# A change to a kernel

A Trainium2 kernel in raw Bass. Each change is traced through the code before it is run; then its result is given, and at the end why.

## The inputs

From the reference program:

~~~python
D_MODEL = 1024
BATCH = 1
SEQ = 256
DEPTH = 1
CHUNK = 64
D_CONV = 3 * D_MODEL // 4
CONV_WIDTH = 31
D_SSM = D_MODEL // 4
SSM_GROUP = 16
N_SSM_GROUPS = D_SSM // SSM_GROUP
SSM_STATE = 64
D_IN = 2 * D_CONV + D_SSM + 2 * D_MODEL
N_EXPERTS = 32
TOP_K = 4
D_FF_EXPERT = D_MODEL
SWIGLU_LIMIT = 7.0
SWIGLU_ALPHA = 1.702
MOE_BLOCK = 256
NORM_EPS = 1e-6
kernel_name = "hybrid_conformer_s5_moe_block"
_drawn_inputs = setup_inputs
def setup_inputs(seed: int = 0) -> dict:
    key = jax.random.key(seed)
    ks = jax.random.split(key, 32)
    f32 = jnp.float32
    L, D, G, P, H = DEPTH, D_MODEL, N_SSM_GROUPS, SSM_STATE, SSM_GROUP
    E, F = N_EXPERTS, D_FF_EXPERT
    def nrm(k, shape, scale):
        return jax.random.normal(k, shape, f32) * scale
    log_step = jax.random.uniform(ks[9], (L, G), f32, math.log(1e-3), math.log(1e-1))
    a_re = -0.5 + nrm(ks[7], (L, G, P), 0.01)
    a_im = math.pi * jnp.arange(P, dtype=f32)[None, None, :] + nrm(ks[8], (L, G, P), 0.01)
    return {
        "x": nrm(ks[0], (BATCH, SEQ, D), 1.0),
        "norm_mix_g": 1.0 + nrm(ks[1], (L, D), 0.05),
        "w_in": nrm(ks[2], (L, D, D_IN), D ** -0.5),
        "conv_w": nrm(ks[3], (L, CONV_WIDTH, D_CONV), CONV_WIDTH ** -0.5),
        "conv_b": nrm(ks[4], (L, D_CONV), 0.02),
        "conv_ln_g": 1.0 + nrm(ks[5], (L, D_CONV), 0.05),
        "conv_ln_b": nrm(ks[6], (L, D_CONV), 0.02),
        "w_conv_out": nrm(ks[10], (L, D_CONV, D), D_CONV ** -0.5),
        "ssm_a_re": a_re,
        "ssm_a_im": a_im,
        "ssm_log_step": log_step,
        "ssm_b_re": nrm(ks[11], (L, G, P, H), (2 * H) ** -0.5),
        "ssm_b_im": nrm(ks[12], (L, G, P, H), (2 * H) ** -0.5),
        "ssm_c_re": nrm(ks[13], (L, G, H, P), (2 * P) ** -0.5),
        "ssm_c_im": nrm(ks[14], (L, G, H, P), (2 * P) ** -0.5),
        "ssm_d": nrm(ks[15], (L, D_SSM), 1.0),
        "w_ssm_glu": nrm(ks[16], (L, D_SSM, D_SSM), D_SSM ** -0.5),
        "b_ssm_glu": nrm(ks[17], (L, D_SSM), 0.02),
        "w_ssm_out": nrm(ks[18], (L, D_SSM, D), D_SSM ** -0.5),
        "w_out": nrm(ks[19], (L, D, D), D ** -0.5),
        "norm_ffn_g": 1.0 + nrm(ks[20], (L, D), 0.05),
        "w_router": nrm(ks[21], (L, D, E), D ** -0.5),
        "b_router": nrm(ks[22], (L, E), 0.01),
        "w_gate_up": nrm(ks[23], (L, E, D, 2 * F), D ** -0.5),
        "b_gate_up": nrm(ks[24], (L, E, 2 * F), 0.02),
        "w_down": nrm(ks[25], (L, E, F, D), F ** -0.5),
        "b_down": nrm(ks[26], (L, E, D), 0.02),
        "norm_final_g": 1.0 + nrm(ks[27], (D,), 0.05),
    }
def setup_inputs(seed=0):
    import zlib
    import numpy as np
    out = dict(_drawn_inputs(seed))
    spreads = {}
    factors = {'conv_ln_b': 2.916,
     'ssm_a_re': 64.0,
     'b_ssm_glu': 7.726,
     'b_gate_up': 5.38,
     'b_down': 6.171,
     'ssm_a_im': 2.75,
     'ssm_b_re': 4.07,
     'ssm_b_im': 5.884,
     'ssm_c_re': 3.614,
     'ssm_c_im': 3.244}
    for name, (base, spread) in spreads.items():
        noise = np.random.default_rng([zlib.crc32(name.encode()), seed]).standard_normal(out[name].shape)
        drawn = base * np.exp(spread * noise) if base else spread * noise
        out[name] = __import__('jax').numpy.asarray(drawn.astype(out[name].dtype))
    for name, factor in factors.items():
        out[name] = (out[name] * factor).astype(out[name].dtype)
    return out
~~~

## The kernel

This version passes the check below. Parts that the changes do not touch are left out, as marked.

~~~python
import numpy as np
import concourse.bass as bass
from concourse import mybir
from contextlib import ExitStack
F32 = mybir.dt.float32
BF16 = mybir.dt.bfloat16
I32 = mybir.dt.int32
U32 = mybir.dt.uint32
ALU = mybir.AluOpType
ACT = mybir.ActivationFunctionType
AX = mybir.AxisListType
D = 1024
T = 256
TT = T // 128
KD = D // 128
DC = 768
KC = DC // 128
W = 31
DS = 256
G, P, H = 16, 64, 16
ST = G * P // 128
E = 32
TOPK = 4
FF = 1024
CAP = 64
MORE = T // CAP - 1
EPS = 1e-6
CH = 2048
SLOTS = 24
PER = 12
NCH = 15
WRING = 6
ORDER = [3, 0, 4, 1, 6, 5, 2] + list(range(7, 15))
TWO_PI = 6.283185307179586
C1 = 6.28125
C2 = float(np.float32(np.round((TWO_PI - C1) * 2 ** 20) / 2 ** 20))
C3 = float(TWO_PI - C1 - C2)
ROUND = 12582912.0
LEVELS = 8
BLOCK_STEPS = 15
AGAIN_STEPS = 6
MORE_STEPS = MORE * BLOCK_STEPS + AGAIN_STEPS
def build(nc, x, norm_mix_g, w_in, conv_w, conv_b, conv_ln_g, conv_ln_b, w_conv_out,
          ssm_a_re, ssm_a_im, ssm_log_step, ssm_b_re, ssm_b_im, ssm_c_re, ssm_c_im, ssm_d,
          w_ssm_glu, b_ssm_glu, w_ssm_out, w_out, norm_ffn_g, w_router, b_router,
          w_gate_up, b_gate_up, w_down, b_down, norm_final_g, out):
    with ExitStack() as ctx:
        def sb(name, shape, dt=F32):
            return ctx.enter_context(nc.sbuf_tensor(name, shape, dt))
        def sem(name):
            return ctx.enter_context(nc.semaphore(name))
        ring = sb("ring", [128, SLOTS * CH])
        def at(slot, n, off=0):
            return ring[:, slot * CH + off:slot * CH + off + n]
        def grid(ap, *dims):
            names = "abcd"[:len(dims)]
            sizes = {c: d for c, d in zip(names[1:], dims[1:])}
            return ap.rearrange(f"p ({' '.join(names)}) -> p {' '.join(names)}", **sizes)
        wconv = grid(at(6, 3 * CH), KC, D)
        wssm = grid(at(12, CH), 2, D)
        wout = grid(at(13, 4 * CH), KD, D)
        wglu = grid(at(22, 512, 1536), 2, DS)
        cosT, sinT = grid(at(9, CH), ST, T), grid(at(10, CH), ST, T)
        braw = grid(at(11, CH), 2, ST, 128)
        bu = [grid(at(11, 512, 512 * i), 2, T) for i in range(2)]
        wz = [grid(at(11, 512, 1024 + 512 * i), 2, T) for i in range(2)]
        ygelu, yglu = grid(at(11, 512), 2, T), grid(at(11, 512, 512), 2, T)
        xr = grid(at(17, CH), TT, D)
        gateC = grid(at(17, CH), KD, T)
        gateS = grid(at(18, CH), KD, T)
        tab_tmp = at(18, 1024), at(18, 1024, 1024)
        bias32 = ring[0:96, 16 * CH:17 * CH]
        bT = grid(at(19, CH), ST, 2, 128)
        cT = grid(at(20, CH), ST, 2, 128)
        PADT = T + W - 1
        vT = grid(at(21, KC * PADT), KC, PADT)
        silu = grid(at(21, KC * T), KC, T)
        conv = grid(at(22, KC * T), KC, T)
        craw = grid(at(23, CH), 2, ST, 128)
# ... lines 80 to 92 left out
        wrt = grid(at(19, KD * E, D), KD, E)
        bdown = ring[0:E, 20 * CH:20 * CH + D]
        tri, ones = at(20, 128, 1024), at(20, 128, 1152)
        rows = sb("rows", [128, TT, D])
        x_sb = rows
        area = sb("area", [128, 3584])
        hT = grid(area[:, 0:2048], KD, T)
        uT = grid(area[:, 2048:2560], 2, T)
        q_pool = grid(area[:, 2560:3072], 2, T)
        sig_a = grid(area[:, 3072:3584], 2, T)
        mean, rstdc = area[:, 3072:3328], area[:, 3328:3584]
        gc, sg, lc = area[:, 0:512], area[:, 512:1024], area[:, 1024:1536]
        actT = grid(area[:, 1536:2048], 4, 128)
        hrow, yrow = area[:, 2048:2560], area[:, 2560:3072]
        heT = grid(area[:, 3072:3584], 4, 128)
        ident = sb("ident", [128, 128])
        iota = sb("iota", [128, T], BF16)
        rank = sb("rank", [128, TT, E + 1])
        gate = sb("gate", [128, TT, E + 1])
        pick = sb("pick", [128, TT, CAP])
        spread = sb("spread", [128, TT, 2, CAP])
# ... lines 114 to 120 left out
        par = late[:, 0:54]
        taps = grid(late[:, 54:54 + KC * W], KC, W)
        mag = late[:, 240:248]
        par_rows = ring[0:54, 12 * CH:12 * CH + 128]
        tap_rows = at(22, DC)[0:W, :]
# ... lines 126 to 134 left out
        bank = [ctx.enter_context(nc.psum_tensor(f"bank{i}", [128, 512], F32)) for i in range(8)]
        p_ls, p_g, p_cb, p_lg, p_lb = par[:, 0:8], par[:, 8:16], par[:, 16:22], par[:, 22:28], par[:, 28:34]
        p_d, p_bg, p_re, p_im = par[:, 34:36], par[:, 36:38], par[:, 38:46], par[:, 46:54]
        log_steps = ring[0:ST, 12 * CH + 1018:12 * CH + 1020]
        ss, rstd, ss4 = sm[:, 0:2], sm[:, 2:4], sm[:, 4:8]
        top_sum, neg_top = sm[:, 8:10], sm[:, 10:12]
        dt8, th, lrdt, kk, rr, ra, den, t1, t2, fr, fi, pool_tmp = (at(12, ST, 900 + ST * n) for n in range(12))
        x_in = sem("x_in")
        par_in = sem("par_in")
        tap_in = sem("tap_in")
        ls_rows = sem("ls_rows")
        ssm_in = sem("ssm_in")
        c_in = sem("c_in")
        bias_in = sem("bias_in")
        glu_in = sem("glu_in")
        win_in = [sem(f"win_in{i}") for i in range(WRING)]
        wconv_in = sem("wconv_in")
        wssm_in = sem("wssm_in")
        wout_in = sem("wout_in")
        ffn_in = sem("ffn_in")
        down_in = sem("down_in")
        fin_in = sem("fin_in")
        slot_in = [sem(f"slot_in{i}") for i in range(SLOTS)]
        stored = sem("stored")
        dve_own = sem("dve_own")
        pool_own = sem("pool_own")
        act_own = sem("act_own")
        consts = sem("consts")
        params_pe = sem("params_pe")
        params_sb = sem("params_sb")
        x_sq = sem("x_sq")
        var_x = sem("var_x")
        std_x = sem("std_x")
        xr_ready = sem("xr_ready")
        xT_pe = sem("xT_pe")
        hT_ready = sem("hT_ready")
        act_dt = sem("act_dt")
        dve_th = sem("dve_th")
        act_mag = sem("act_mag")
        dve_rr = sem("dve_rr")
        act_sin = sem("act_sin")
# ... lines 176 to 180 left out
        win_pe = sem("win_pe")
# ... lines 182 to 194 left out
        conv_done = sem("conv_done")
# ... lines 196 to 251 left out
        block = ctx.enter_context(nc.Block())
        win_v = w_in[0].rearrange("(k p) n -> p k n", p=128)
        gu_v = w_gate_up[0].rearrange("e (k p) n -> e k p n", p=128)
        dn_v = w_down[0].rearrange("e (c k p) n -> e c p k n", k=2, p=128)
        @block.sync
        def _(sp):
            sp.dma_start(x_sb[:, :, :], x[0].rearrange("(t p) n -> p t n", p=128)).then_inc(x_in, 16)
            sp.dma_start(tap_rows, conv_w[0]).then_inc(tap_in, 16)
            for ri, src in enumerate((ssm_c_re, ssm_c_im)):
                sp.dma_start(cld[:, ri, :, :], src[0].rearrange("(c g) h p -> (g h) c p", c=2)).then_inc(c_in, 16)
            for ri, src in enumerate((ssm_b_re, ssm_b_im)):
                sp.dma_start(ssb[:, ri, :, :], src[0].rearrange("(t g) p h -> (g p) t h", g=2)).then_inc(ssm_in, 16)
            sp.wait_ge(par_in, 16 * 9)
            def load_win(c):
                if c >= WRING:
                    sp.wait_ge(win_pe, c - WRING + 1)
                sp.dma_start(grid(at(c % WRING, CH), KD, 256),
                             win_v[:, :, ORDER[c] * 256:ORDER[c] * 256 + 256]).then_inc(win_in[c % WRING], 16)
            for c in range(WRING):
                load_win(c)
            sp.dma_start(wglu, w_ssm_glu[0].rearrange("(k p) n -> p k n", p=128)).then_inc(glu_in, 16)
            for c in range(WRING, 9):
                load_win(c)
            for c in range(9, NCH):
                load_win(c)
            sp.dma_start(wconv, w_conv_out[0].rearrange("(k p) n -> p k n", p=128)).then_inc(wconv_in, 16)
            sp.wait_ge(biasb_ready, 1)
            sp.dma_start(wout, w_out[0].rearrange("(k p) n -> p k n", p=128)).then_inc(wout_in, 16)
            sp.wait_ge(tables, 1)
            sp.wait_ge(dve_f, 1)
            sp.dma_start(wssm, w_ssm_out[0].rearrange("(k p) n -> p k n", p=128)).then_inc(wssm_in, 16)
            def load(e, j, half):
                if j < KD:
                    src, dst = gu_v[e, j], at(half * PER + j, CH)
                else:
                    src, dst = dn_v[e, j - KD], grid(at(half * PER + j, CH), 2, D)
                sp.dma_start(dst, src).then_inc(slot_in[half * PER + j], 16)
            sp.wait_ge(bu_pe, ST)
            sp.dma_start(gffn, norm_ffn_g.to_broadcast([128, D])).then_inc(ffn_in, 16)
# ... lines 291 to 298 left out
            for j in (3, 4, 5, 0, 1, 2):
                sp.wait_ge(win_pe, NCH - WRING + (j - (NCH - WRING)) % WRING + 1)
                load(0, j, 0)
            sp.wait_ge(silu_ready, KC)
            load(1, 10, 1)
            sp.wait_ge(ssm_pe, 4)
# ... lines 305 to 339 left out
        def _(pool):
            own = [0]
            def link(ins):
                own[0] += 1
                ins.then_inc(pool_own, 1)
                pool.wait_ge(pool_own, own[0])
            g = nc.gpsimd
            link(g.memset(ident[:, :], 0.0))
            g.affine_select(out=ident[:, :], in_=ident[:, :], compare_op=ALU.not_equal, fill=1.0, base=0,
                            pattern=[[-1, 128]], channel_multiplier=1).then_inc(consts, 1)
            pool.wait_ge(par_in, 16 * 9)
            g.tensor_copy(par_rows[0:ST, :].rearrange("t (g p) -> t g p", g=2),
                          log_steps.unsqueeze(2).to_broadcast([ST, 2, P])).then_inc(ls_rows, 1)
            g.memset(vT[:, :, 0:W - 1], 0.0).then_inc(consts, 1)
            link(g.memset(gmask[:, 0, :], 1.0))
            link(g.affine_select(out=gmask[:, 0, :], in_=gmask[:, 0, :], compare_op=ALU.is_ge, fill=0.0, base=0,
                                 pattern=[[-H, 8]], channel_multiplier=1))
# ... lines 357 to 373 left out
            for s in range(3):
                link(g.affine_select(out=esel[:, :], in_=esel[:, :], compare_op=ALU.not_equal, fill=1.0,
                                     base=-E * s, pattern=[[-1, E + 1]], channel_multiplier=1))
            g.memset(esel[:, E:E + 1], 0.0).then_inc(consts, 1)
            g.iota(iota[:, :], pattern=[[1, T]], base=0, channel_multiplier=0,
                   allow_small_or_imprecise_dtypes=True).then_inc(consts, 1)
            link(g.memset(braw[:, :, :, :], 0.0))
            pool.wait_ge(dve_f, 1)
# ... lines 382 to 392 left out
            for k in range(LEVELS):
                L = 1 << k
# ... lines 395 to 415 left out
            for t in range(ST):
# ... lines 417 to 427 left out
                pool.wait_ge(turned, t + 1)
            g.memset(rank[:, :, E:E + 1], -1.0).then_inc(consts, 1)
            g.memset(gate[:, :, E:E + 1], 0.0).then_inc(consts, 1)
            g.memset(spT[:, :, :, :], 0.0).then_inc(consts, 1)
            pool.wait_ge(y_pe, ST)
            g.memset(ones, 1.0).then_inc(consts, 1)
            link(g.memset(tri, 1.0))
            g.affine_select(out=tri, in_=tri, compare_op=ALU.is_gt, fill=0.0, base=0,
                            pattern=[[1, 128]], channel_multiplier=-1).then_inc(consts, 1)
        @block.scalar
        def _(act):
            s = nc.scalar
            act.dma_start(log_steps, ssm_log_step[0].rearrange("(t g) -> t g", g=2)).then_inc(par_in, 16)
            r0 = ST
            for src, n in ((norm_mix_g, 8), (conv_b, 6), (conv_ln_g, 6), (conv_ln_b, 6), (ssm_d, 2), (b_ssm_glu, 2)):
                act.dma_start(par_rows[r0:r0 + n, :], src[0].rearrange("(k p) -> k p", p=128)).then_inc(par_in, 16)
                r0 += n
            for src in (ssm_a_re, ssm_a_im):
                act.dma_start(par_rows[r0:r0 + ST, :], src[0].rearrange("(t g) p -> t (g p)", g=2)).then_inc(par_in, 16)
                r0 += ST
            for n in range(3):
                act.dma_start(bias32[32 * n:32 * n + 32, :], b_gate_up[0]).then_inc(bias_in, 16)
            act.wait_ge(x_in, 16)
            for t in range(TT):
                s.activation(xr[:, t, :], x_sb[:, t, :], ACT.Square, accum_out=ss[:, t:t + 1]).then_inc(x_sq, 1)
            act.wait_ge(var_x, 1)
            s.activation(rstd, ss, ACT.Sqrt).then_inc(std_x, 1)
            act.wait_ge(params_pe, 1)
            s.activation(par[:, :], bank[0][:, 0:54], ACT.Copy).then_inc(params_sb, 1)
            s.activation(taps[:, :, :], bank[0][:, 64:64 + KC * W].rearrange("p (k w) -> p k w", w=W), ACT.Copy)\
                .then_inc(params_sb, 1)
            act.wait_ge(params_sb, 1)
            for k in range(KD // 2, KD):
                act.wait_ge(xT_pe, k // 2 + 1)
                s.activation(hT[:, k, :], bank[4 + k // 2][:, k % 2 * T:k % 2 * T + T], ACT.Copy, scale=p_g[:, k:k + 1]).then_inc(hT_ready, 1)
            s.activation(dt8, p_ls, ACT.Exp).then_inc(act_dt, 1)
            act.wait_ge(dve_th, 1)
            s.activation(mag, lrdt, ACT.Exp).then_inc(act_mag, 1)
            act.wait_ge(dve_rr, 1)
            s.activation(pw[:, 0, 1, :], rr, ACT.Sin).then_inc(act_sin, 1)
            s.activation(pw[:, 0, 0, :], ra, ACT.Sin).then_inc(act_sin, 1)
            def take(n):
                c = ORDER[n]
                src = bank[4 + n % 4][:, :]
                act.wait_ge(win_pe, n + 1)
                if c in (3, 4, 5):
                    if c > 3:
                        act.wait_ge(win_dve, c - 3)
                    s.activation(sig_a, grid(src, 2, T), ACT.Sigmoid).then_inc(win_act, 1)
                elif c == 6:
                    s.activation(uT, grid(src, 2, T), ACT.Copy).then_inc(win_act, 1)
                elif c < 11:
                    s.activation(gateC[:, 2 * (c - 7):2 * (c - 7) + 2, :], grid(src, 2, T), ACT.Sigmoid).then_inc(win_act, 1)
                else:
                    s.activation(gateS[:, 2 * (c - 11):2 * (c - 11) + 2, :], grid(src, 2, T), ACT.Sigmoid).then_inc(win_act, 1)
            def bu_copy(t):
                act.wait_ge(bu_pe, t + 1)
                if t >= 2:
                    act.wait_ge(turned, t - 1)
                s.activation(bu[t % 2], grid(bank[t % 2][:, :], 2, T), ACT.Copy).then_inc(bu_sb, 1)
            take(0)
            for n in range(8):
                act.wait_ge(rawT_pe, n // 4 * 4 + 4)
                dst = (cT, bT)[n // 4]
                s.activation(dst[:, 2 * (n % 4):2 * (n % 4) + 2, :, :].rearrange("p t r c -> p (t r) c"),
                             grid(bank[n % 4][:, :], 4, 128), ACT.Copy).then_inc(rawT_sb, 1)
                if n == 3:
                    take(2)
# ... lines 496 to 514 left out
            for k in range(KC):
                act.wait_ge(centred, k + 1)
                s.activation(silu[:, k, :], conv[:, k, :], ACT.Square).then_inc(conv_sq, 1)
            take(14)
            act.wait_ge(glu_pe, 1)
# ... lines 520 to 527 left out
            for t in range(TT):
# ... lines 529 to 533 left out
                act.wait_ge(var_h, t + 1)
                s.activation(rstd[:, t:t + 1], ss[:, t:t + 1], ACT.Sqrt).then_inc(std_h, 1)
            for t in range(TT):
                act.wait_ge(h2T_pe, 2 * t + 1)
                s.activation(h2T[:, t, 0:4, :], grid(bank[4 + 2 * t][:, :], 4, 128), ACT.Copy).then_inc(h2T_act, 1)
            for t in range(TT):
                act.wait_ge(top8, t + 1)
                s.activation(pe4[:, t, :], v8[:, t, 0:TOPK], ACT.Exp, bias=neg_top[:, t:t + 1],
                             accum_out=top_sum[:, t:t + 1]).then_inc(probs, 1)
            act.wait_ge(gmT_pe, 1)
            s.activation(gmT, bank[7][0:E, 0:T], ACT.Copy).then_inc(gmT_sb, 1)
            def h_row_copy():
                return s.activation(hrow, bank[6][:, :], ACT.Copy)
            def h_T_copy():
                return s.activation(heT, grid(bank[7][:, :], 4, 128), ACT.Copy)
            def a_T_copy():
                return s.activation(actT, grid(bank[7][:, :], 4, 128), ACT.Copy)
            def y_row_copy():
                return s.activation(yrow, bank[6][:, :], ACT.Copy)
            def sigmoid():
                return s.activation(sg, gc, ACT.Sigmoid, scale=1.702)
            def spread_copy():
                s.activation(spT[0:64, 0, :, :], grid(bank[6][0:64, 0:T], 2, 128), ACT.Copy)
                return s.activation(spT[64:128, 1, :, :], grid(bank[6][64:128, 0:T], 2, 128), ACT.Copy)
# ... lines 558 to 602 left out
            for t in range(TT):
# ... lines 604 to 608 left out
                act.wait_ge(var_f, t + 1)
                s.activation(rstd[:, t:t + 1], ss[:, t:t + 1], ACT.Sqrt).then_inc(std_f, 1)
        @block.vector
        def _(dve):
            v = nc.vector
            own = [0]
            def link(ins):
                own[0] += 1
                ins.then_inc(dve_own, 1)
                dve.wait_ge(dve_own, own[0])
            def var_of_sum(n):
                return v.tensor_scalar(ss, ss, 1.0 / n, EPS, ALU.mult, ALU.add)
            dve.wait_ge(x_sq, TT)
            var_of_sum(D).then_inc(var_x, 1)
            dve.wait_ge(std_x, 1)
            link(v.reciprocal(rstd, rstd))
            for t in range(TT):
                v.tensor_scalar(xr[:, t, :], x_sb[:, t, :], rstd[:, t:t + 1], None, ALU.mult).then_inc(xr_ready, 1)
            dve.wait_ge(params_sb, 1)
            for k in range(KD // 2):
                dve.wait_ge(xT_pe, k // 2 + 1)
                v.tensor_scalar(hT[:, k, :], bank[4 + k // 2][:, k % 2 * T:k % 2 * T + T], p_g[:, k:k + 1], None, ALU.mult).then_inc(hT_ready, 1)
            dve.wait_ge(act_dt, 1)
            v.tensor_tensor(th, p_im, dt8, ALU.mult)
            link(v.tensor_tensor(lrdt, p_re, dt8, ALU.mult))
            link(v.tensor_scalar(kk, th, 1.0 / TWO_PI, ROUND, ALU.mult, ALU.add))
            v.tensor_scalar(kk, kk, -ROUND, None, ALU.add).then_inc(dve_th, 1)
            dve.wait_ge(dve_th, 1)
            link(v.scalar_tensor_tensor(rr, kk, -C1, th, ALU.mult, ALU.add))
# ... lines 638 to 667 left out
            v.tensor_tensor(bbar[:, 1, :, :], bbar[:, 1, :, :], btmp[:, :, :], ALU.add).then_inc(dve_f, 1)
            dve.wait_ge(bias_in, 48)
            for n in range(3):
                for m in range(n):
# ... lines 672 to 678 left out
            def gated(j):
                n = ORDER.index(j)
                dve.wait_ge(win_pe, n + 1)
                dve.wait_ge(win_act, (1, 2, 4)[j])
                v.tensor_tensor(vT[:, 2 * j:2 * j + 2, W - 1:PADT], sig_a, grid(bank[4 + n % 4][:, :], 2, T),
                                ALU.mult).then_inc(win_dve, 1)
                dve.wait_ge(win_dve, j + 1)
            def convolve(j):
                for w in range(W):
                    for k in (2 * j, 2 * j + 1):
                        src = vT[:, k, w:w + T]
                        if w == 0:
                            ins = v.tensor_scalar(conv[:, k, :], src, taps[:, k, 0:1], p_cb[:, k:k + 1], ALU.mult, ALU.add)
                        else:
                            dve.wait_ge(dve_own, own[0] - 1 if w < W - 1 or k == 2 * j else own[0])
                            ins = v.scalar_tensor_tensor(conv[:, k, :], src, taps[:, k, w:w + 1], conv[:, k, :],
                                                         ALU.mult, ALU.add)
                        if w == W - 1:
                            ins.then_inc(conv_done, 1)
                        else:
                            own[0] += 1
                            ins.then_inc(dve_own, 1)
                dve.wait_ge(conv_done, 2 * j + 2)
            dve.wait_ge(consts, 2)
            gated(0)
            dve.wait_ge(raw_ready, 1)
            dve.wait_ge(params_sb, 2)
            convolve(0)
            gated(1)
            convolve(1)
            gated(2)
            for t in range(ST):
                dve.wait_ge(turned, t + 1)
                if t == 0:
                    dve.wait_ge(rawT_pe, 8)
                for ri in range(2):
# ... lines 715 to 720 left out
                cb = cosT[:, t, :].unsqueeze(1).to_broadcast([128, 2, T])
                sb_ = sinT[:, t, :].unsqueeze(1).to_broadcast([128, 2, T])
                v.tensor_tensor(xs[t % 2], zz, cb, ALU.mult)
                link(v.tensor_tensor(q_dve, zz, sb_, ALU.mult))
                v.tensor_tensor(xs[t % 2][:, 0, :], xs[t % 2][:, 0, :], q_dve[:, 1, :], ALU.subtract)
                v.tensor_tensor(xs[t % 2][:, 1, :], xs[t % 2][:, 1, :], q_dve[:, 0, :], ALU.add).then_inc(states, 1)
                dve.wait_ge(states, t + 1)
            convolve(2)
            dve.wait_ge(y_pe, ST)
            dve.wait_ge(turned, ST)
            for c in range(2):
                last = v.scalar_tensor_tensor(yglu[:, c, :], uT[:, c, :], p_d[:, c:c + 1], bank[3][:, c * T:c * T + T],
                                              ALU.mult, ALU.add)
            last.then_inc(y_pre, 1)
            dve.wait_ge(mean_pe, 1)
            link(v.tensor_scalar(mean, bank[0][:, 0:T], 1.0 / DC, None, ALU.mult))
            for k in range(KC):
                v.tensor_tensor(conv[:, k, :], conv[:, k, :], mean, ALU.subtract).then_inc(centred, 1)
# ... lines 739 to 743 left out
            link(v.reciprocal(rstdc, rstdc))
            dve.wait_ge(centred, KC)
            for k in range(KC):
                v.tensor_tensor(conv[:, k, :], conv[:, k, :], rstdc, ALU.mult).then_inc(scaled, 1)
# ... lines 748 to 759 left out
            def row_var(t):
                link(v.tensor_tensor(ss[:, t:t + 1], ss4[:, 2 * t:2 * t + 1], ss4[:, 2 * t + 1:2 * t + 2], ALU.add))
                return v.tensor_scalar(ss[:, t:t + 1], ss[:, t:t + 1], 1.0 / D, EPS, ALU.mult, ALU.add)
            def normed(t, dst, g):
                link(v.reciprocal(rstd[:, t:t + 1], rstd[:, t:t + 1]))
                for h in range(2):
                    c = slice(h * 512, h * 512 + 512)
                    last = v.scalar_tensor_tensor(dst[:, c], bank[2 * t + h][:, :], rstd[:, t:t + 1], g[:, c], ALU.mult, ALU.mult)
                return last
# ... lines 769 to 781 left out
            for t in range(TT):
                v.tensor_scalar(neg_top[:, t:t + 1], v8[:, t, 0:1], -1.0, None, ALU.mult).then_inc(top8, 1)
            for t in range(TT):
                last = v.max_index(out=idx8[:, t, :], in_max=v8[:, t, :], in_values=lg[:, t, :])
            link(last)
            link(v.tensor_copy(idxf, idx8))
            selv = sel.rearrange("p (t k) e -> p t k e", t=TT)
            dve.wait_ge(consts, 4)
            for t in range(TT):
                last = v.tensor_tensor(selv[:, t], iota[:, 0:E].unsqueeze(1).to_broadcast([128, TOPK, E]),
# ... lines 792 to 818 left out
            def picks(e, slot, buf):
                for t in range(TT):
                    v.tensor_scalar(pick[:, t, :], slot, rank[:, t, bass.ds(e, 1)], None, ALU.is_equal)
                return v.tensor_copy(onehot[:, buf, :], esel[:, bass.ds(e, 1)].to_broadcast([96, CAP]))
            def spreads(e, slot):
                both = slot.unsqueeze(1).to_broadcast([128, 2, CAP])
                for t in range(TT):
                    last = v.tensor_scalar(spread[:, t, :, :], both, rank[:, t, bass.ds(e, 1)], gate[:, t, bass.ds(e, 1)],
                                           ALU.is_equal, ALU.mult)
                return last
            def clip_gate():
                return v.tensor_scalar(gc, bank[4][:, :], 7.0, None, ALU.min)
            def clip_lin():
                return v.tensor_scalar(lc, bank[5][:, :], 7.0, -7.0, ALU.min, ALU.max)
            def lin_times_gate():
                return v.scalar_tensor_tensor(lc, lc, 1.0, gc, ALU.add, ALU.mult)
            def times_sigmoid():
                return v.tensor_tensor(lc, lc, sg, ALU.mult)
            first = iota[:, 0:CAP]
            dve.wait_ge(consts, 9)
            dve.wait_ge(gmT_sb, 1)
            dve.wait_ge(nums_ready, 1)
# ... lines 841 to 843 left out
            with dve.Fori(0, E // 2) as i:
                for half in range(2):
                    e = i * 2 + half
                    dve.wait_ge(h_pe, e + 1)
                    picks(e + 1, first, 1 - half).then_inc(pick_ready, 1)
                    dve.wait_ge(chunk_used, e * PER + KD)
                    clip_gate().then_inc(g_clip, 1)
                    clip_lin().then_inc(lin_ready, 1)
# ... lines 852 to 884 left out
                dve.wait_ge(std_f, t + 1)
                normed(t, at(1 + t, D), at(0, D)).then_inc(o_ready, 1)
        @block.tensor
        def _(pe):
            mm, tr = nc.tensor.matmul, nc.tensor.transpose
            pe.wait_ge(consts, 1)
            pe.wait_ge(par_in, 16 * 9)
            pe.wait_ge(ls_rows, 1)
            pe.wait_ge(tap_in, 16)
            tr(bank[0][:, 0:54], par_rows[:, :], ident[0:54, 0:54])
            for k in range(KC):
                last = tr(bank[0][:, 64 + k * W:64 + k * W + W], tap_rows[:, k * 128:k * 128 + 128], ident[0:W, 0:W])
            last.then_inc(params_pe, 1)
            pe.wait_ge(xr_ready, TT)
            for k in range(KD):
                for t in range(TT):
                    last = tr(bank[4 + k // 2][:, (k % 2) * T + t * 128:(k % 2) * T + t * 128 + 128],
                              xr[:, t, k * 128:k * 128 + 128], ident[:, :])
                if k % 2:
                    last.then_inc(xT_pe, 1)
            ACT_TAKES = {n: i + 1 for i, n in enumerate([0, 2, 4, 5] + list(range(7, NCH)))}
            DVE_TAKES = {1: 1, 3: 2, 6: 3}
            def freed(n):
                if n in DVE_TAKES:
                    pe.wait_ge(win_dve, DVE_TAKES[n])
                else:
                    pe.wait_ge(win_act, ACT_TAKES[n])
            def project(n):
                if n >= 4:
                    freed(n - 4)
                pe.wait_ge(win_in[n % WRING], 16 * (n // WRING + 1))
                w = grid(at(n % WRING, CH), KD, 256)
                for m in range(2):
                    for k in range(KD):
                        last = mm(bank[4 + n % 4][:, m * T:m * T + T], w[:, k, m * 128:m * 128 + 128], hT[:, k, :],
                                  start=(k == 0), stop=(k == KD - 1))
                last.then_inc(win_pe, 1)
            def raw_transpose(raw, n0):
                for n in range(4):
                    for q in range(4):
                        last = tr(bank[n][:, q * 128:q * 128 + 128], raw[:, q % 2, 2 * n + q // 2, :], ident[:, :])
                    last.then_inc(rawT_pe, 1)
            def bu_mm(t):
                if t >= 2:
                    pe.wait_ge(bu_sb, t - 1)
                for ri in range(2):
                    last = mm(bank[t % 2][:, ri * T:ri * T + T], bT[:, t, ri, :], uT[:, t // 4, :], start=True, stop=True)
                last.then_inc(bu_pe, 1)
            def y_mm(t):
                pe.wait_ge(states, t + 1)
                for ri in range(2):
                    last = mm(bank[3][:, t // 4 * T:t // 4 * T + T], cT[:, t, ri, :], xs[t % 2][:, ri, :],
                              start=(t % 4 == 0 and ri == 0), stop=(t % 4 == 3 and ri == 1))
                last.then_inc(y_pe, 1)
            pe.wait_ge(hT_ready, KD)
            project(0)
            project(1)
            pe.wait_ge(raw_ready, 1)
            pe.wait_ge(params_sb, 2)
            raw_transpose(craw, 0)
            project(2)
            project(3)
            pe.wait_ge(raw_ready, 2)
            pe.wait_ge(rawT_sb, 4)
            raw_transpose(braw, 4)
            project(4)
            project(5)
            pe.wait_ge(rawT_sb, 8)
            freed(4)
            for t in range(4):
                bu_mm(t)
# ... lines 956 to 963 left out
            project(13)
            pe.wait_ge(consts, 8)
            pe.wait_ge(conv_done, KC)
            pe.wait_ge(bu_sb, ST)
            for k in range(KC):
# ... lines 969 to 1030 left out
            for t in range(TT):
                pe.wait_ge(h2T_act, t + 1)
                pe.wait_ge(h2T_dve, t + 1)
                for k in range(KD):
                    mm(bank[4 + 2 * t][:, 0:E], h2T[:, t, k, :], wrt[:, k, :], start=(k == 0), stop=False)
                mm(bank[4 + 2 * t][:, 0:E], ones[0:1, :], brow[:, :], start=False, stop=True).then_inc(logits_pe, 1)
            pe.wait_ge(consts, 9)
            pe.wait_ge(mask_ready, 1)
            pe.wait_ge(top8, TT)
# ... lines 1040 to 1042 left out
            mm(bank[6][0:1, 0:E], ones[:, 0:1], mask[:, 0, :], start=True, stop=False)
            mm(bank[6][0:1, 0:E], ones[:, 0:1], mask[:, 1, :], start=False, stop=True).then_inc(cum_pe, 1)
            pe.wait_ge(gates_ready, 1)
            for t in range(TT):
# ... lines 1047 to 1054 left out
            def gather():
                for t in range(TT):
                    for h in range(2):
                        last = mm(bank[6][64 * h:64 * h + 64, :], pick[:, t, :], rows[:, t, h * 512:h * 512 + 512],
                                  start=(t == 0), stop=(t == TT - 1))
                return last
            def transposes(src):
                for m in range(4):
                    last = tr(bank[7][:, m * 128:m * 128 + 128], src[:, m * 128:m * 128 + 128], ident[:, :])
                return last
            def spread_transposes():
                for t in range(TT):
                    last = tr(bank[6][:, t * 128:t * 128 + 128], spread[:, t, :, :].rearrange("p a b -> p (a b)"), ident[:, :])
                return last
            def gate_up(half, buf, uses=None):
                for b in range(2):
                    for h in range(2):
# ... lines 1072 to 1083 left out
                return last
            def down(half, uses=None):
                for k in range(KD):
                    if uses is not None and k % 2 == 0:
                        pe.wait_ge(slot_in[half * PER + KD + k // 2], uses)
                    w = grid(at(half * PER + KD + k // 2, CH), 2, D)
                    for h in range(2):
                        last = mm(bank[6][64 * h:64 * h + 64, :], actT[:, k % 4, k // 4 * 64:k // 4 * 64 + 64],
                                  w[:, k % 2, h * 512:h * 512 + 512], start=(k == 0), stop=(k == KD - 1))
                    if uses is not None and k % 2:
                        last.then_inc(chunk_used, 1)
                return last
            def scatter():
                for n in range(4):
                    last = mm(bank[n][:, :], spT[:, n % 2, n // 2, :], yrow, start=False, stop=False, skip_group_check=True)
                return last
# ... lines 1100 to 1159 left out
_INS = ["x", "norm_mix_g", "w_in", "conv_w", "conv_b", "conv_ln_g", "conv_ln_b", "w_conv_out",
# ... lines 1161 to 1163 left out
def kernel(**inputs):
    import concourse.bacc as bacc
    from concourse.bass_utils import run_bass_kernel_spmd
    nc = bacc.Bacc("TRN2", target_bir_lowering=False, num_devices=1, dynamic_dma_scratch_size=64)
    arrays = {n: np.ascontiguousarray(inputs[n]) for n in _INS}
    args = [nc.dram_tensor(n, arrays[n].shape, F32, kind="ExternalInput").ap() for n in _INS]
    out = nc.dram_tensor("out", (1, T, D), F32, kind="ExternalOutput").ap()
    build(nc, *args, out)
    r = run_bass_kernel_spmd(nc, [arrays], core_ids=[0])
    return r.results[0]["out"]
~~~

## The check

Each version is built for the chip and then run in the instruction-level simulator with its race detector on. The run must end, and the outputs must be finite and agree with the reference within bounds. A version can fail by a data race, a semaphore race, a deadlock, NaN or inf, wrong values, a read of memory that it has not written, or a refusal by the build. The simulator fills memory that was never written with NaN and refuses most reads of bytes that still belong to an earlier tile.

## Change 1, to the kernel above

~~~diff
--- before.py
+++ after.py
@@ -36,6 +36,7 @@
 C2 = float(np.float32(np.round((TWO_PI - C1) * 2 ** 20) / 2 ** 20))
 C3 = float(TWO_PI - C1 - C2)
 ROUND = 12582912.0
+SCAN_TAPS = 4
 LEVELS = 8
 BLOCK_STEPS = 15
 AGAIN_STEPS = 6
@@ -65,7 +66,7 @@
         bu = [grid(at(11, 512, 512 * i), 2, T) for i in range(2)]
         wz = [grid(at(11, 512, 1024 + 512 * i), 2, T) for i in range(2)]
         ygelu, yglu = grid(at(11, 512), 2, T), grid(at(11, 512, 512), 2, T)
-        xr = grid(at(17, CH), TT, D)
+        squares = grid(at(17, CH), TT, D)
         gateC = grid(at(17, CH), KD, T)
         gateS = grid(at(18, CH), KD, T)
         tab_tmp = at(18, 1024), at(18, 1024, 1024)
@@ -99,6 +100,8 @@
         hT = grid(area[:, 0:2048], KD, T)
         uT = grid(area[:, 2048:2560], 2, T)
         q_pool = grid(area[:, 2560:3072], 2, T)
+        ones_1, diag = area[:, 2560:2688], grid(area[:, 2688:2944], TT, 128)
+        rstd_all = area[:, 3072:3328]
         sig_a = grid(area[:, 3072:3584], 2, T)
         mean, rstdc = area[:, 3072:3328], area[:, 3328:3584]
         gc, sg, lc = area[:, 0:512], area[:, 512:1024], area[:, 1024:1536]
@@ -139,7 +142,7 @@
         ss, rstd, ss4 = sm[:, 0:2], sm[:, 2:4], sm[:, 4:8]
         top_sum, neg_top = sm[:, 8:10], sm[:, 10:12]
         dt8, th, lrdt, kk, rr, ra, den, t1, t2, fr, fi, pool_tmp = (at(12, ST, 900 + ST * n) for n in range(12))
-        x_in = sem("x_in")
+        x_in = [sem(f"x_in{t}") for t in range(TT)]
         par_in = sem("par_in")
         tap_in = sem("tap_in")
         ls_rows = sem("ls_rows")
@@ -158,15 +161,16 @@
         stored = sem("stored")
         dve_own = sem("dve_own")
         pool_own = sem("pool_own")
-        act_own = sem("act_own")
         consts = sem("consts")
         params_pe = sem("params_pe")
         params_sb = sem("params_sb")
         x_sq = sem("x_sq")
         var_x = sem("var_x")
         std_x = sem("std_x")
-        xr_ready = sem("xr_ready")
-        xT_pe = sem("xT_pe")
+        ones_ready = sem("ones_ready")
+        diag_ready = sem("diag_ready")
+        spread_pe = sem("spread_pe")
+        rstd_sb = sem("rstd_sb")
         hT_ready = sem("hT_ready")
         act_dt = sem("act_dt")
         dve_th = sem("dve_th")
@@ -255,24 +259,34 @@
         dn_v = w_down[0].rearrange("e (c k p) n -> e c p k n", k=2, p=128)
         @block.sync
         def _(sp):
-            sp.dma_start(x_sb[:, :, :], x[0].rearrange("(t p) n -> p t n", p=128)).then_inc(x_in, 16)
+            for t in range(TT):
+                sp.dma_start(x_sb[:, t, :], x[0, t * 128:t * 128 + 128, :]).then_inc(x_in[t], 16)
+            sp.dma_start(log_steps, ssm_log_step[0].rearrange("(t g) -> t g", g=2)).then_inc(par_in, 16)
+            r0 = ST
+            for src, n in ((norm_mix_g, 8), (conv_b, 6), (conv_ln_g, 6), (conv_ln_b, 6), (ssm_d, 2), (b_ssm_glu, 2)):
+                sp.dma_start(par_rows[r0:r0 + n, :], src[0].rearrange("(k p) -> k p", p=128)).then_inc(par_in, 16)
+                r0 += n
+            for src in (ssm_a_re, ssm_a_im):
+                sp.dma_start(par_rows[r0:r0 + ST, :], src[0].rearrange("(t g) p -> t (g p)", g=2)).then_inc(par_in, 16)
+                r0 += ST
+            def load_win(c):
+                if c >= WRING:
+                    sp.wait_ge(win_pe, c - WRING + 1)
+                sp.dma_start(grid(at(c % WRING, CH), KD, 256),
+                             win_v[:, :, ORDER[c] * 256:ORDER[c] * 256 + 256]).then_inc(win_in[c % WRING], 16)
+            load_win(0)
             sp.dma_start(tap_rows, conv_w[0]).then_inc(tap_in, 16)
             for ri, src in enumerate((ssm_c_re, ssm_c_im)):
                 sp.dma_start(cld[:, ri, :, :], src[0].rearrange("(c g) h p -> (g h) c p", c=2)).then_inc(c_in, 16)
             for ri, src in enumerate((ssm_b_re, ssm_b_im)):
                 sp.dma_start(ssb[:, ri, :, :], src[0].rearrange("(t g) p h -> (g p) t h", g=2)).then_inc(ssm_in, 16)
-            sp.wait_ge(par_in, 16 * 9)
-            def load_win(c):
-                if c >= WRING:
-                    sp.wait_ge(win_pe, c - WRING + 1)
-                sp.dma_start(grid(at(c % WRING, CH), KD, 256),
-                             win_v[:, :, ORDER[c] * 256:ORDER[c] * 256 + 256]).then_inc(win_in[c % WRING], 16)
-            for c in range(WRING):
+            load_win(1)
+            for n in range(3):
+                sp.dma_start(bias32[32 * n:32 * n + 32, :], b_gate_up[0]).then_inc(bias_in, 16)
+            for c in range(2, WRING):
                 load_win(c)
             sp.dma_start(wglu, w_ssm_glu[0].rearrange("(k p) n -> p k n", p=128)).then_inc(glu_in, 16)
-            for c in range(WRING, 9):
-                load_win(c)
-            for c in range(9, NCH):
+            for c in range(WRING, NCH):
                 load_win(c)
             sp.dma_start(wconv, w_conv_out[0].rearrange("(k p) n -> p k n", p=128)).then_inc(wconv_in, 16)
             sp.wait_ge(biasb_ready, 1)
@@ -347,6 +361,7 @@
             link(g.memset(ident[:, :], 0.0))
             g.affine_select(out=ident[:, :], in_=ident[:, :], compare_op=ALU.not_equal, fill=1.0, base=0,
                             pattern=[[-1, 128]], channel_multiplier=1).then_inc(consts, 1)
+            g.memset(ones_1, 1.0).then_inc(ones_ready, 1)
             pool.wait_ge(par_in, 16 * 9)
             g.tensor_copy(par_rows[0:ST, :].rearrange("t (g p) -> t g p", g=2),
                           log_steps.unsqueeze(2).to_broadcast([ST, 2, P])).then_inc(ls_rows, 1)
@@ -437,30 +452,19 @@
         @block.scalar
         def _(act):
             s = nc.scalar
-            act.dma_start(log_steps, ssm_log_step[0].rearrange("(t g) -> t g", g=2)).then_inc(par_in, 16)
-            r0 = ST
-            for src, n in ((norm_mix_g, 8), (conv_b, 6), (conv_ln_g, 6), (conv_ln_b, 6), (ssm_d, 2), (b_ssm_glu, 2)):
-                act.dma_start(par_rows[r0:r0 + n, :], src[0].rearrange("(k p) -> k p", p=128)).then_inc(par_in, 16)
-                r0 += n
-            for src in (ssm_a_re, ssm_a_im):
-                act.dma_start(par_rows[r0:r0 + ST, :], src[0].rearrange("(t g) p -> t (g p)", g=2)).then_inc(par_in, 16)
-                r0 += ST
-            for n in range(3):
-                act.dma_start(bias32[32 * n:32 * n + 32, :], b_gate_up[0]).then_inc(bias_in, 16)
-            act.wait_ge(x_in, 16)
-            for t in range(TT):
-                s.activation(xr[:, t, :], x_sb[:, t, :], ACT.Square, accum_out=ss[:, t:t + 1]).then_inc(x_sq, 1)
+            for t in range(TT):
+                act.wait_ge(x_in[t], 16)
+                s.activation(squares[:, t, :], x_sb[:, t, :], ACT.Square, accum_out=ss[:, t:t + 1]).then_inc(x_sq, 1)
             act.wait_ge(var_x, 1)
             s.activation(rstd, ss, ACT.Sqrt).then_inc(std_x, 1)
             act.wait_ge(params_pe, 1)
-            s.activation(par[:, :], bank[0][:, 0:54], ACT.Copy).then_inc(params_sb, 1)
-            s.activation(taps[:, :, :], bank[0][:, 64:64 + KC * W].rearrange("p (k w) -> p k w", w=W), ACT.Copy)\
+            s.activation(par[:, :], bank[7][:, 0:54], ACT.Copy).then_inc(params_sb, 1)
+            act.wait_ge(spread_pe, 1)
+            s.activation(rstd_all, bank[6][:, 0:T], ACT.Copy).then_inc(rstd_sb, 1)
+            s.activation(dt8, p_ls, ACT.Exp).then_inc(act_dt, 1)
+            act.wait_ge(params_pe, 2)
+            s.activation(taps[:, :, :], bank[7][:, 64:64 + KC * W].rearrange("p (k w) -> p k w", w=W), ACT.Copy)\
                 .then_inc(params_sb, 1)
-            act.wait_ge(params_sb, 1)
-            for k in range(KD // 2, KD):
-                act.wait_ge(xT_pe, k // 2 + 1)
-                s.activation(hT[:, k, :], bank[4 + k // 2][:, k % 2 * T:k % 2 * T + T], ACT.Copy, scale=p_g[:, k:k + 1]).then_inc(hT_ready, 1)
-            s.activation(dt8, p_ls, ACT.Exp).then_inc(act_dt, 1)
             act.wait_ge(dve_th, 1)
             s.activation(mag, lrdt, ACT.Exp).then_inc(act_mag, 1)
             act.wait_ge(dve_rr, 1)
@@ -622,12 +626,14 @@
             var_of_sum(D).then_inc(var_x, 1)
             dve.wait_ge(std_x, 1)
             link(v.reciprocal(rstd, rstd))
-            for t in range(TT):
-                v.tensor_scalar(xr[:, t, :], x_sb[:, t, :], rstd[:, t:t + 1], None, ALU.mult).then_inc(xr_ready, 1)
+            dve.wait_ge(consts, 1)
+            for t in range(TT):
+                v.tensor_scalar(diag[:, t, :], ident[:, :], rstd[:, t:t + 1], None, ALU.mult).then_inc(diag_ready, 1)
             dve.wait_ge(params_sb, 1)
-            for k in range(KD // 2):
-                dve.wait_ge(xT_pe, k // 2 + 1)
-                v.tensor_scalar(hT[:, k, :], bank[4 + k // 2][:, k % 2 * T:k % 2 * T + T], p_g[:, k:k + 1], None, ALU.mult).then_inc(hT_ready, 1)
+            dve.wait_ge(rstd_sb, 1)
+            for k in range(KD):
+                v.scalar_tensor_tensor(hT[:, k, :], bank[k // 2][:, k % 2 * T:k % 2 * T + T], p_g[:, k:k + 1],
+                                       rstd_all, ALU.mult, ALU.mult).then_inc(hT_ready, 1)
             dve.wait_ge(act_dt, 1)
             v.tensor_tensor(th, p_im, dt8, ALU.mult)
             link(v.tensor_tensor(lrdt, p_re, dt8, ALU.mult))
@@ -683,29 +689,30 @@
                 v.tensor_tensor(vT[:, 2 * j:2 * j + 2, W - 1:PADT], sig_a, grid(bank[4 + n % 4][:, :], 2, T),
                                 ALU.mult).then_inc(win_dve, 1)
                 dve.wait_ge(win_dve, j + 1)
-            def convolve(j):
-                for w in range(W):
+            last_tap = {}
+            def taps_of(j, ws):
+                for w in ws:
                     for k in (2 * j, 2 * j + 1):
                         src = vT[:, k, w:w + T]
                         if w == 0:
                             ins = v.tensor_scalar(conv[:, k, :], src, taps[:, k, 0:1], p_cb[:, k:k + 1], ALU.mult, ALU.add)
                         else:
-                            dve.wait_ge(dve_own, own[0] - 1 if w < W - 1 or k == 2 * j else own[0])
+                            dve.wait_ge(dve_own, last_tap[k])
                             ins = v.scalar_tensor_tensor(conv[:, k, :], src, taps[:, k, w:w + 1], conv[:, k, :],
                                                          ALU.mult, ALU.add)
                         if w == W - 1:
                             ins.then_inc(conv_done, 1)
                         else:
                             own[0] += 1
+                            last_tap[k] = own[0]
                             ins.then_inc(dve_own, 1)
-                dve.wait_ge(conv_done, 2 * j + 2)
             dve.wait_ge(consts, 2)
             gated(0)
             dve.wait_ge(raw_ready, 1)
             dve.wait_ge(params_sb, 2)
-            convolve(0)
+            taps_of(0, range(W))
             gated(1)
-            convolve(1)
+            taps_of(1, range(W))
             gated(2)
             for t in range(ST):
                 dve.wait_ge(turned, t + 1)
@@ -724,8 +731,9 @@
                 link(v.tensor_tensor(q_dve, zz, sb_, ALU.mult))
                 v.tensor_tensor(xs[t % 2][:, 0, :], xs[t % 2][:, 0, :], q_dve[:, 1, :], ALU.subtract)
                 v.tensor_tensor(xs[t % 2][:, 1, :], xs[t % 2][:, 1, :], q_dve[:, 0, :], ALU.add).then_inc(states, 1)
+                taps_of(2, range(SCAN_TAPS * t, SCAN_TAPS * (t + 1) if t < ST - 1 else W))
                 dve.wait_ge(states, t + 1)
-            convolve(2)
+            dve.wait_ge(conv_done, KC)
             dve.wait_ge(y_pe, ST)
             dve.wait_ge(turned, ST)
             for c in range(2):
@@ -888,20 +896,19 @@
         def _(pe):
             mm, tr = nc.tensor.matmul, nc.tensor.transpose
             pe.wait_ge(consts, 1)
+            for t in range(TT):
+                pe.wait_ge(x_in[t], 16)
+                for k in range(KD):
+                    tr(bank[k // 2][:, (k % 2) * T + t * 128:(k % 2) * T + t * 128 + 128],
+                       x_sb[:, t, k * 128:k * 128 + 128], ident[:, :])
             pe.wait_ge(par_in, 16 * 9)
             pe.wait_ge(ls_rows, 1)
-            pe.wait_ge(tap_in, 16)
-            tr(bank[0][:, 0:54], par_rows[:, :], ident[0:54, 0:54])
-            for k in range(KC):
-                last = tr(bank[0][:, 64 + k * W:64 + k * W + W], tap_rows[:, k * 128:k * 128 + 128], ident[0:W, 0:W])
-            last.then_inc(params_pe, 1)
-            pe.wait_ge(xr_ready, TT)
-            for k in range(KD):
-                for t in range(TT):
-                    last = tr(bank[4 + k // 2][:, (k % 2) * T + t * 128:(k % 2) * T + t * 128 + 128],
-                              xr[:, t, k * 128:k * 128 + 128], ident[:, :])
-                if k % 2:
-                    last.then_inc(xT_pe, 1)
+            tr(bank[7][:, 0:54], par_rows[:, :], ident[0:54, 0:54]).then_inc(params_pe, 1)
+            pe.wait_ge(ones_ready, 1)
+            for t in range(TT):
+                pe.wait_ge(diag_ready, t + 1)
+                last = mm(bank[6][:, t * 128:t * 128 + 128], ones_1, diag[:, t, :], start=True, stop=True)
+            last.then_inc(spread_pe, 1)
             ACT_TAKES = {n: i + 1 for i, n in enumerate([0, 2, 4, 5] + list(range(7, NCH)))}
             DVE_TAKES = {1: 1, 3: 2, 6: 3}
             def freed(n):
@@ -916,10 +923,12 @@
                 w = grid(at(n % WRING, CH), KD, 256)
                 for m in range(2):
                     for k in range(KD):
+                        if n == 0 and m == 0:
+                            pe.wait_ge(hT_ready, k + 1)
                         last = mm(bank[4 + n % 4][:, m * T:m * T + T], w[:, k, m * 128:m * 128 + 128], hT[:, k, :],
                                   start=(k == 0), stop=(k == KD - 1))
                 last.then_inc(win_pe, 1)
-            def raw_transpose(raw, n0):
+            def raw_transpose(raw):
                 for n in range(4):
                     for q in range(4):
                         last = tr(bank[n][:, q * 128:q * 128 + 128], raw[:, q % 2, 2 * n + q // 2, :], ident[:, :])
@@ -936,17 +945,21 @@
                     last = mm(bank[3][:, t // 4 * T:t // 4 * T + T], cT[:, t, ri, :], xs[t % 2][:, ri, :],
                               start=(t % 4 == 0 and ri == 0), stop=(t % 4 == 3 and ri == 1))
                 last.then_inc(y_pe, 1)
-            pe.wait_ge(hT_ready, KD)
             project(0)
+            pe.wait_ge(tap_in, 16)
+            pe.wait_ge(params_sb, 1)
+            for k in range(KC):
+                last = tr(bank[7][:, 64 + k * W:64 + k * W + W], tap_rows[:, k * 128:k * 128 + 128], ident[0:W, 0:W])
+            last.then_inc(params_pe, 1)
             project(1)
             pe.wait_ge(raw_ready, 1)
             pe.wait_ge(params_sb, 2)
-            raw_transpose(craw, 0)
+            raw_transpose(craw)
             project(2)
             project(3)
             pe.wait_ge(raw_ready, 2)
             pe.wait_ge(rawT_sb, 4)
-            raw_transpose(braw, 4)
+            raw_transpose(braw)
             project(4)
             project(5)
             pe.wait_ge(rawT_sb, 8)
~~~

### Trace

1. Hunks in order.
- `SCAN_TAPS = 4` is added.
- `xr` (slot 17) becomes `squares`.
- `ones_1`, `diag` (area 2560:2944) and `rstd_all` (3072:3328) are new views.
- `x_in` becomes two semaphores; `act_own`, `xr_ready` and `xT_pe` go; `ones_ready`, `diag_ready`, `spread_pe` and `rstd_sb` come.
- SP takes over the parameter and bias DMAs, loses `sp.wait_ge(par_in, 16 * 9)`, and loads x in two halves.
- Pool writes `ones_1`.
- ACT loses its DMAs, `act.wait_ge(params_sb, 1)` and its half of hT; it copies `par` and `taps` from bank 7 and `rstd_all` from bank 6.
- DVE builds `diag` and all of hT.
- `convolve` becomes `taps_of`, with taps of j=2 inside the scan.
- PE transposes raw x into banks 0 to 3, parameters into bank 7, the spread into bank 6, and the tap rows after `project(0)`.

2. Is the mathematics of hT kept? `mm(bank[6][:, t*128:...], ones_1, diag[:, t, :])` sums column n of a diagonal matrix, so every partition gets rstd of token t*128+n. `rstd_all` is [128, 256]. hT[:, k, :] is then x transposed times `p_g[:, k]` times rstd. Values agree. The `scalar_tensor_tensor` has one PSUM tensor, one SBUF tensor and a pointer scalar, which is within the one-PSUM-input rule of the Trainium skill's PSUM page.

3. Who writes before each new read? `ones_1`: Pool memset, `ones_ready` 1, PE waits 1. `diag`: DVE waits `consts` 1 for ident, and `link(v.reciprocal(rstd, rstd))` orders rstd; PE waits `diag_ready` 1, then 2. x: `pe.wait_ge(x_in[t], 16)` and the same on ACT. All closed.

4. Are the x transposes finished before DVE reads banks 0 to 3? No semaphore is attached to them. They precede the parameter transpose and the spread matmuls on PE, and the Trainium skill's TensorE page says MATMULs complete in program order. `spread_pe` to `rstd_sb` therefore covers banks 0 to 3.

5. Bank reuse.
- Bank 7: par copied (`params_sb` 1), PE waits 1 before the tap transposes; ACT waits `params_pe` 2; PE waits `params_sb` 2 before `raw_transpose(craw)`, hence before `project(3)` writes bank 7.
- Bank 6: `project(2)` follows hT_ready 8, which DVE gives only after `rstd_sb`.
- Banks 0 to 3: `raw_transpose` follows hT_ready 8.
- Bank 4: `project(0)` runs while DVE reads banks 0 to 3, so no shared bank.
The chain orders each.

6. Area overlaps. `sig_a` covers `rstd_all`; `take(0)` waits `win_pe` 1, after hT_ready 8, so DVE's reads are done. `q_pool` covers `ones_1` and `diag`; the Pool lines that write it are left out, while `bu_sb` and later signals come long after the spread. Slot 17: `gateC` follows `squares` on ACT, and `var_x` carries x_sq 2 back to ACT.

7. SP without the par_in wait. Loads go to slots 0 to 5, `par_rows` and `log_steps` are in slot 12, bias32 in slot 16, wglu in slot 22 columns 1536:2048 against tap_rows 0:768. No overlap. Waits on `par_in` 144 and `bias_in` 48 are full totals, so no partial count is relied on.

8. Deadlock? ACT: squares, std_x, `params_pe` 1 (PE needs par_in and ls_rows), `spread_pe` (PE needs diag_ready, DVE needs only std_x and consts), `rstd_sb`, Exp, then `params_pe` 2. PE reaches the second increment after `project(0)`, which needs hT_ready 8; DVE gives that from `params_sb` 1 and `rstd_sb` 1, both already issued by ACT. DVE's `act_dt` also precedes the ACT wait. SP's first `win_pe` wait is `load_win(6)`, after all needed loads. No cycle.

9. Taps. t=0 gives w 0 to 3, t=3 gives 12 to 15, t=7 gives `range(28, 31)`. Total 31. For w=1, k=4 the wait is last_tap[4], set by w=0; for w=30, k=5 it is last_tap[5] from w=29. The `link` calls in the scan only raise dve_own further, and `last_tap` holds absolute values. `conv_done` 6 is waited by DVE and PE before conv is used further. vT of j=2 is covered by `dve.wait_ge(win_dve, j + 1)`. Closed.

10. The removed ACT block: which wait went with it? Before, `act.wait_ge(params_sb, 1)` stood between ACT's write of `par` and ACT's first reads of it: `p_g` as a scale, and `s.activation(dt8, p_ls, ACT.Exp)`. The p_g reads moved to DVE. The Exp stayed on ACT, and `p_ls` is `par[:, 0:8]`. The question is whether some other wait orders it.

11. ACT now runs: par copy with params_sb +1; wait `spread_pe` 1; rstd_all copy; Exp reading par[:, 0:8]. Does `spread_pe` imply the par copy finished? PE reaches the spread through consts, x_in, par_in, ls_rows, ones_ready and diag_ready. Its first wait on `params_sb` comes after `project(0)`. `diag_ready` on DVE comes before DVE's `dve.wait_ge(params_sb, 1)`. So `spread_pe` can be raised with no knowledge of the par copy, possibly before it starts. Nothing on ACT waits for `rstd_sb` either.

12. Does ACT's queue close it? It issues in FIFO order, which orders starts. The Bass rules call same-engine waits often required because pipelines are deep, and the VectorE page measures a stale read of a ScalarE accumulator output used as the next operation's scale. That page also says one intervening operation removed the staleness on DVE, so a wrong value on silicon is doubtful here. The check, though, tests for an ordering. The kernel's own `taps_of` puts a semaphore wait even where the other k's instruction intervenes, and `link` follows the same pattern. The write and read of par[:, 0:8] are left unordered by any semaphore.

13. Remaining ACT neighbours: mag reads `lrdt` after dve_th, the Sin inputs after dve_rr. DVE's reads of `p_im` and `p_re` follow its own params_sb wait. Nothing more is found.

14. Weighing: arithmetic, banks, counts and progress hold. One unordered pair remains on every schedule: ACT's write of `par` and ACT's Exp of `p_ls`, whose wait left with the deleted block. It is met early. The forecast is a data race report; the doubt is whether the detector treats the intervening ACT operation as enough.

Verdict before the run: it fails with a data race (chance of passing: 27 in 100).

### Result

The version failed with a data race.

~~~text
RaceCondition: Single-core race (core 0)
READ(spread) without proper synchronization with prior op WRITE(spread) which is Activation instruction #4, but this READ is only synchronized with Activation instructions through #3.
Prior Instruction I-718 : ACT Activation wait:S[params_pe]>=1 out=[dt.float32@spread_set:[[256, 128], [1, 54]]] in=[dt.float32@bank7_set:[[512, 128], [1, 54]], 0, 1, 0] func=ActivationFunctionType.Copy  update:S[params_sb]++1
Current Instruction I-721 : ACT Activation out=[dt.float32@ring_set+25476:[[49152, 128], [1, 8]]] in=[dt.float32@spread_set:[[256, 128], [1, 8]], 0, 1, 0] func=ActivationFunctionType.Exp  update:S[act_dt]++1
~~~

## Trying a fix

Steps 10 to 12 found this fault: I-718, Activation #4, writes spread_set columns 0 to 53 (`par`), and I-721, the Exp, reads the first 8 (`p_ls`) synchronized only through #3. The repair restores ACT's wait on `params_sb` 1 before the Exp.

~~~diff
--- before.py
+++ after.py
@@ -462,4 +462,5 @@
             act.wait_ge(spread_pe, 1)
             s.activation(rstd_all, bank[6][:, 0:T], ACT.Copy).then_inc(rstd_sb, 1)
+            act.wait_ge(params_sb, 1)
             s.activation(dt8, p_ls, ACT.Exp).then_inc(act_dt, 1)
             act.wait_ge(params_pe, 2)
~~~

Only the `par` copy can supply count 1 of `params_sb`, so the wait orders it before the Exp. The copy was issued earlier on ACT, so no cycle arises, and the `taps` increment follows the wait. The remaining risk is a second fault hidden behind this early stop, in the bank handoffs, the interleaved taps or left-out lines; the printed orders look closed, so a pass is likely. Chance of passing: 88 in 100.

The patched version passed the check.

The run confirms that the added wait is enough for the checker; the patched version was not run on a chip. The patch cures the fault: it supplies the completion that the Exp's input needs. It gives up only the Exp's freedom to start before the `par` copy has finished, and undoes no other part of the change. The same wait placed before the `rstd_all` copy would also serve, but would hold that copy too.

## Why change 1 failed

The deciding rule is the checker's: a read on the same engine needs synchronisation that traces back to the completion of the write, and issue order does not supply it. The Bass rules agree that same-engine waits are often required. Before the change, the deleted block's `act.wait_ge(params_sb, 1)` stood between the two.

Harm on a chip was not tested: the `rstd_all` copy intervenes, and the VectorE page's measurement of one intervening operation as enough was made on DVE.

The trace in hindsight. The forecast was right. Steps 10 and 11 decided it, by asking which wait left with the removed ACT block and showing that `spread_pe` carries no knowledge of the `par` copy. Both steps hold. Recounted: 9 × 16 = 144 for `par_in`; 31 taps with 28 to 30 at t=7; `params_sb` 1 before the tap transposes.

The result settles the doubt of step 14: the intervening `rstd_all` copy does not satisfy the checker. The patched version, which adds only the wait, bears out the conclusions of steps 2 to 9 as far as the check tests them. Step 6 rested partly on left-out Pool lines that write `q_pool`.

To carry over. To carry over: when a block is removed from the stream of ACT, DVE or Pool, list the later reads and writes that its waits also covered, and check that for each of them some remaining wait or an explicit drain traces back to the completion of the earlier instruction; an intervening compute instruction on the same queue does not satisfy this checker.
